# A change to a kernel

A Trainium2 kernel in raw Bass. Each change is traced through the code before it is run; then its result is given, and at the end why.

## The inputs

From the reference program:

~~~python
D_MODEL = 2048
BATCH = 1
SEQ = 256
DEPTH = 2
CHUNK = 64
N_A_LAYERS = DEPTH // 2
N_B_LAYERS = DEPTH - N_A_LAYERS
MEM_LEN = 256
MEM_HEADS = 4
MEM_WIDTH = D_MODEL // 4
MEM_HEAD_DIM = MEM_WIDTH // MEM_HEADS
MAIN_WIDTH = D_MODEL - MEM_WIDTH
SSM_HEAD_DIM = 64
SSM_HEADS = MAIN_WIDTH // SSM_HEAD_DIM
SSM_GROUPS = 4
SSM_STATE = 128
CONV_WIDTH = 4
SSM_CONV_DIM = MAIN_WIDTH + 2 * SSM_GROUPS * SSM_STATE
IN_A_WIDTH = MAIN_WIDTH + SSM_CONV_DIM + SSM_HEADS + MEM_WIDTH
DT_MIN = 1e-3
DT_MAX = 1e-1
ATTN_HEAD_DIM = 64
ATTN_HEADS = MAIN_WIDTH // ATTN_HEAD_DIM
KV_HEADS = 4
WINDOW = 128
WINDOW_CHUNKS = WINDOW // CHUNK
ROPE_THETA = 10000.0
IN_B_WIDTH = MAIN_WIDTH + MEM_WIDTH
KV_WIDTH = 2 * KV_HEADS * ATTN_HEAD_DIM
PEER_HEADS = 8
PEER_KEYS = 128
PEER_EXPERTS = PEER_KEYS * PEER_KEYS
PEER_QUERY_DIM = 128
PEER_TOPK = 16
PEER_BLOCK = 128
DEEPNORM_ALPHA = (2.0 * DEPTH) ** 0.25
DEEPNORM_BETA = (8.0 * DEPTH) ** -0.25
LN_EPS = 1e-5
RMS_EPS = 1e-5
~~~

The reference program's inputs, by name, type and shape:

~~~text
x: float32 [1, 256, 2048]
mem: float32 [1, 256, 2048]
positions: int32 [1, 256]
w_in_a: float32 [1, 2048, 4632]
conv_w: float32 [1, 4, 2560]
conv_b: float32 [1, 2560]
dt_bias: float32 [1, 24]
a_log: float32 [1, 24]
d_skip: float32 [1, 24]
ssm_norm_g: float32 [1, 1536]
w_kv_shared: float32 [2048, 512]
w_in_b: float32 [1, 2048, 2048]
attn_sinks: float32 [1, 24]
w_mem_kv: float32 [2, 2048, 1024]
w_out: float32 [2, 2048, 2048]
ln_g: float32 [2, 2, 2048]
ln_b: float32 [2, 2, 2048]
peer_wq: float32 [2, 2048, 1024]
peer_subkeys: float32 [2, 8, 2, 128, 64]
peer_u: float32 [2, 16384, 2048]
peer_v: float32 [2, 16384, 2048]
~~~

## The kernel

This version passes the check below. Parts that the changes do not touch are left out, as marked.

~~~python
import itertools
import concourse.bass as bass
from concourse import mybir
F32 = mybir.dt.float32
F32R = mybir.dt.float32r
U32 = mybir.dt.uint32
I32 = mybir.dt.int32
BF16 = mybir.dt.bfloat16
ALU = mybir.AluOpType
ACT = mybir.ActivationFunctionType
AX = mybir.AxisListType
P = 128
TOK = 256
NT = TOK // P
D = 2048
KC = D // P
# ... lines 17 to 20 left out
QX = 4
CQ = KC // QX
# ... lines 23 to 121 left out
    def __init__(self, eng, sem, settled=None):
        self.settled = settled
        self.eng, self.sem, self.n = eng, sem, 0
# ... lines 125 to 140 left out
def build(nc, dram):
    ctxs = []
    def sem(name):
        c = nc.semaphore(name)
        ctxs.append(c)
        return c.__enter__()
# ... lines 147 to 158 left out
    xh, xl = xx[:, :, 0, :], xx[:, :, 1, :]
# ... lines 160 to 173 left out
    iota = sb("iota", [P, P], F32)[:, :]
# ... lines 175 to 207 left out
    lcon = A(28560, 3, P)
    dtw = A(28944, KC, SSM_HEADS)
    dts = A(29328, 12, 48)
    nrm = A(1536, 4, TOK)
    ident_in = A(29904, P)
    ysq = A(0, 2, GC, TOK)
    tri_r = nc.alloc_sbuf_tensor_at("tri_r", [P, 2, P], F32R, offset=arena_at + 4 * 26256)
    adt_r = nc.alloc_sbuf_tensor_at("adt_r", [P, 2, 48], F32R, offset=arena_at + 4 * 26512)
    dtw_f = nc.alloc_sbuf_tensor_at("dtw_r", [P, (KC + 2) * 2 * SSM_HEADS], F32R, offset=arena_at + 4 * 9360)
    dtw_r = dtw_f[:, :].rearrange("p (c w h) -> p c w h", w=2, h=SSM_HEADS)
    dt_c = A(29904, TOK)
    ident_b, later_b = A(26608, P // 2, dt=BF16), A(26672, P // 2, dt=BF16)
    ssb = A(0, 3, 4, TOK)
    pt = A(3072, 2, 2, 2 * TOK)
    asm = A(5120, 3, 5, 4)
    proj1 = A(9360, S_INB, TOK)
    kdup = A(21648, KV_HEADS, TOK)
    vn1 = A(22672, NT, TOK)
    rcon = A(23184, 3 * P + SEEN)
    vn1_mid = A(27920, 4 * 64)
    cs = A(24080, 2, TOK)
    rtmp = A(24592, 2, 2, TOK)
    posi = A(25616, TOK, dt=I32)
    ang = A(25872, 8, TOK)
    kvt_all = A(0, S_MEM, TOK)
    vn_spill = A(4096, 2, 512)
    xn = A(0, NT, D)
    xt = A(4096, KC, TOK)
    lnst = A(20200, NT, 4, 6)
    lnmv = A(20300, NT, 8)
    qt = A(8192, PEER_H, TOK)
    subk = A(10240, PEER_H, KEYS)
    sc = A(12288, UNITS, 2, KEYS)
    sw = A(16384, 2, 2, KEYS)
    top_v = A(16896, 2, TOPK)
    top_i = A(16928, 2, TOPK, dt=U32)
    top_f = A(16960, 2, TOPK)
    cand = A(16992, 2, TOPK, TOPK)
    best_v = A(17504, TOPK)
    best_i = A(17520, 3, TOPK, dt=U32)
    best_f = A(17568, 2, TOPK)
    pick = A(17600, 2 * TOPK, TOPK)
    sel = A(18112, 3, UNITS * TOPK)
    gsm = A(18880, 2, UNITS)
    gsm_s = par[:, R_EPS + 1:R_EPS + 2]
    rep = A(18944, P)
    idx_f = A(19072, P)
    h_kept = A(0, KEPT, ND)
    gate_of = A(KEPT * ND, S_EXP - KEPT, ND)
    gbuf = [A(S_EXP * ND + j * D, D) for j in range(SLOTS)]
    xrep = A(S_EXP * ND + SLOTS * D, D)
    vacc, y_tile, low_t = xrep, xrep, gbuf[0]
    gate_s = sel_t[:, 0, 0:PAIRS]
    gate_t = par[:, R_DTB:R_DTB + ND]
    raw_full = [sem(f"raw_full{j}") for j in range(RAW_SLABS)]
    half_in = sem("half_in")
    hi_ready, lo_ready, piece_used = sem("hi_ready"), sem("lo_ready"), sem("piece_used")
    evac_done, cross_out, fold_done = sem("evac_done"), sem("cross_out"), sem("fold_done")
    consts_in, l0_in, subk_in, l1_in = (sem(n) for n in ("consts_in", "l0_in", "subk_in", "l1_in"))
    memx_in = [sem(f"memx_in{q}") for q in range(QX)]
    eps_set, ident_loaded = sem("eps_set"), sem("ident_loaded")
    xh_ready, x_ready = sem("xh_ready"), sem("x_ready")
    vtr_ready, vn_ready, spill_done = sem("vtr_ready"), sem("vn_ready"), sem("spill_done")
    conv_done, silu_done = sem("conv_done"), sem("silu_done")
    dt_ready, dtx_ready, dte_ready, dtl_in, dtl_ready = (
        sem(n) for n in ("dt_ready", "dtx_ready", "dte_ready", "dtl_in", "dtl_ready"))
    adt_ready, cs_ready, cs_evac = sem("adt_ready"), sem("cs_ready"), sem("cs_evac")
    cb_ready, cbm_ready = sem("cb_ready"), sem("cbm_ready")
    cbo_ready = sem("cbo_ready")
    xst_ready, xdt_ready = sem("xst_ready"), sem("xdt_ready")
    row_ready, ex_ready, m_ready = (sem(n) for n in ("row_ready", "ex_ready", "m_ready"))
    dtwh_ready, dtw_ready = sem("dtwh_ready"), sem("dtw_ready")
    dtc_ready, dtc_evac = sem("dtc_ready"), sem("dtc_evac")
    adth_ready, adtr_ready = sem("adth_ready"), sem("adtr_ready")
    y_ready, y_done = sem("y_ready"), sem("y_done")
    ysq_ready, ms_ready, rms_ready, cat_ready = (sem(n) for n in ("ysq_ready", "ms_ready", "rms_ready", "cat_ready"))
    s_ready, negm_ready, p_ready, pn_ready = (sem(n) for n in ("s_ready", "negm_ready", "p_ready", "pn_ready"))
    pt_ready, pt_evac, o_ready, o_evac = (sem(n) for n in ("pt_ready", "pt_evac", "o_ready", "o_evac"))
    acth_ready, actl_ready, act_ready = sem("acth_ready"), sem("actl_ready"), sem("act_ready")
    ident_ready = sem("ident_ready")
# ... lines 288 to 293 stand in the diff
    gd_ready, ge_ready, sel_ready, selt_ready, selt_evac = (
        sem(n) for n in ("gd_ready", "ge_ready", "sel_ready", "selt_ready", "selt_evac"))
    onehot_ready, hot_ready, g_ready, g_evac, g_mul = (
        sem(n) for n in ("onehot_ready", "hot_ready", "g_ready", "g_evac", "g_mul"))
    h_stored = [sem(f"h_stored{j}") for j in range(HOUT)]
    h_loaded = [sem(f"h_loaded{j}") for j in range(BODY)]
    trig_in, trig_ready, cossin_ready = sem("trig_in"), sem("trig_ready"), sem("cossin_ready")
    rot_ready, rope_done, kdup_ready, kdup_evac = (sem(n) for n in ("rot_ready", "rope_done", "kdup_ready", "kdup_evac"))
    vtr1_ready, vn1_ready = sem("vtr1_ready"), sem("vn1_ready")
    out_done = sem("out_done")
    xr_ready, xr_evac = sem("xr_ready"), sem("xr_evac")
    sidx_ready, rep_ready, idx_ready = sem("sidx_ready"), sem("rep_ready"), sem("idx_ready")
    gath_in = [sem(f"gath_in{j}") for j in range(SLOTS)]
    slot_free, vacc_ready = sem("slot_free"), sem("vacc_ready")
    gs_ready, hid_ready, hidg_ready = sem("gs_ready"), sem("hid_ready"), sem("hidg_ready")
    low_moved, up_moved = sem("low_moved"), sem("up_moved")
    dup_ready, xz_ready = sem("dup_ready"), sem("xz_ready")
    act_own, dve_own, dve_settled = sem("act_own"), sem("dve_own"), sem("dve_settled")
    w_in, u_in, v_in = dram["w"], dram["u"], dram["v"]
    u_rows, v_rows = dram["urows"], dram["v"].rearrange("c p d -> (c p) d")
    h_dram, spill = dram["h"], dram["spill"]
    ATT = [[(0, m) for m in range(2)], [(0, m) for m in range(2)] + [(1, c) for c in range(MC)]]
    ATT0 = [0, 2]
    def both_heads(s):
        return ssb[:, s, :, :].rearrange("p (a b) c -> p a (b c)", a=2)
    def normalised(layer, g):
        return sum(2 if swa else 1 for swa, _ in (ATT[0] + ATT[1])[:ATT0[layer] + g + 1])
    def with_sink(s, u):
        r, late = u // 2, u % 2
        return both_heads(s)[:, r, LATE_SINK:EARLY_AT] if late else both_heads(s)[:, r, EARLY_AT:EARLY_SINK + 1]
    def raw_piece(p):
        return raw[:, p // 2 % RAW_SLABS, p % 2 * PC:(p % 2 + 1) * PC]
    block_cm = nc.Block()
    block = block_cm.__enter__()
    @block.sync
    def _(sp):
        def slab(src, p):
            n = p // 2
            if n >= RAW_SLABS:
                sp.wait_ge(lo_ready, 2 * (n - RAW_SLABS) + 2)
            sp.dma_start(raw[:, n % RAW_SLABS, :], src).then_inc(raw_full[n % RAW_SLABS], 16)
        def stream(row0, p0, n):
            for k in range(n):
                slab(w_in[row0 + k, :, :], p0 + 2 * k)
        def queries(layer, row, p0):
            stream(row, p0, RAW_SLABS)
            sp.wait_ge(x_ready, QX * (3 if layer == 0 else 5))
            sp.dma_start(subk[:, :, :], dram["subk"][layer, :, :, :]).then_inc(subk_in, 16)
            sp.dma_start(rep, dram["rep"]).then_inc(subk_in, 16)
            stream(row + RAW_SLABS, p0 + 2 * RAW_SLABS, S_WQ - RAW_SLABS)
        def load_x(name, q):
            sp.dma_start(in_raw[:, q * CQ:(q + 1) * CQ, :], dram[name][:, q * CQ:(q + 1) * CQ, :])\
                .then_inc(memx_in[q], 16)
        load_x("memT", 0)
        sp.dma_start(raw[:, 0, 0:PC], w_in[0, :, 0:PC]).then_inc(raw_full[0], 16)
        load_x("memT", 1)
        sp.dma_start(ident_in, dram["ident"]).then_inc(ident_loaded, 16)
        load_x("memT", 2)
        sp.dma_start(raw[:, 0, PC:], w_in[0, :, PC:]).then_inc(half_in, 16)
        load_x("memT", 3)
        stream(1, 2, 1)
        for dst, name in ((iota, "iota"), (par[:, C_CONVW:C_COLS], "cols")):
            sp.dma_start(dst, dram[name]).then_inc(consts_in, 16)
        sp.dma_start(par[:, 0:R_END], dram["rows"].partition_broadcast(P)).then_inc(consts_in, 16)
        sp.dma_start(lcon[:, 0:2, :], dram["tri"]).then_inc(l0_in, 16)
        sp.dma_start(dtw[:, :, :], dram["dtw"]).then_inc(l0_in, 16)
        stream(2, 4, S_MEM // 2 - 2)
        for q in range(QX):
            sp.wait_ge(x_ready, q + 1)
            load_x("xT", q)
        stream(S_MEM // 2, S_MEM, S_MEM // 2)
        stream(S_MEM, P_INA, RAW_SLABS)
        sp.wait_ge(vn_ready, 4)
        sp.dma_start(spill[:, 0:1024], kvt_all[:, 8:12, :]).then_inc(spill_done, 16)
        sp.dma_start(spill[:, 1024:2048], vn_spill[:, :, :]).then_inc(spill_done, 16)
        stream(S_MEM + RAW_SLABS, P_INA + 2 * RAW_SLABS, S_INA + S_OUT - RAW_SLABS)
        queries(0, S_MEM + S_INA + S_OUT, P_WQ0)
        def experts(layer, u0, v0):
            row0 = layer * S_EXP
            def store(k):
# ... lines 374 to 399 left out
        sp.wait_ge(x_ready, QX * 4)
# ... lines 401 to 408 left out
        for q in range(QX):
            sp.wait_ge(xta_ready, 3 * 8 + 2 * (q + 1))
            sp.wait_ge(xtd_ready, 3 * 8 + 2 * (q + 1))
            sp.dma_start(dram["out"][:, q * CQ:(q + 1) * CQ, :], xt[:, q * CQ:(q + 1) * CQ, :]).then_inc(out_done, 16)
        sp.wait_ge(out_done, 16 * QX)
    @block.scalar
    def _(act):
# ... lines 416 to 458 left out
        def high_quarter(n, q):
            act.wait_ge(memx_in[q], 16 * (n + 1))
            nc.scalar.activation(xh[:, q * CQ:(q + 1) * CQ, :], in_raw[:, q * CQ:(q + 1) * CQ, :],
                                 ACT.Copy).then_inc(xh_ready, 1)
# ... lines 463 to 492 left out
        def norm(n, p_end, p_next):
            if n < 3:
                hi(p_next, 0)
            for q in range(QX) if n % 2 else ():
# ... lines 497 to 501 left out
            nc.scalar.activation(lnmv[:, :, 2:3], lnmv[:, :, 1:2], ACT.Sqrt, bias=epsc,
                                 scale=ALPHA * ALPHA).then_inc(std_ready, 1)
            act.wait_ge(rstd_ready, n + 1)
            for b, e in XN_PARTS:
                summed = (y_tile[:, b * 512:e * 512] if n % 2
                          else ps[:, b:e, :].rearrange("p a b -> p (a b)"))
                nc.scalar.activation(xn[:, 0, b * 512:e * 512], summed,
                                     ACT.Identity, bias=lnmv[:, 0, 4:5], scale=lnmv[:, 0, 3:4]).then_inc(xn0_ready, 1)
            if n < 3:
                hi(p_next + 2, 2)
            for q in range(QX):
                b = 2 * q
                act.wait_ge(xtr_ready, 8 * n + b + 1)
                for c in (2 * b, 2 * b + 1):
                    gain, shift = C_LN + 2 * n * KC + c, C_LN + (2 * n + 1) * KC + c
                    nc.scalar.activation(xt[:, c, :], ps[:, b, (c % 2) * TOK:(c % 2 + 1) * TOK], ACT.Identity,
                                         bias=par[:, shift:shift + 1], scale=par[:, gain:gain + 1])\
                        .then_inc(xta_ready, 1)
                if n < 3:
                    act.wait_ge(xta_ready, 8 * n + 2 * (q + 1))
                    act.wait_ge(xtd_ready, 8 * n + 2 * (q + 1))
                    nc.scalar.activation(xh[:, q * CQ:(q + 1) * CQ, :], xt[:, q * CQ:(q + 1) * CQ, :],
                                         ACT.Copy).then_inc(xh_ready, 1)
# ... lines 525 to 756 left out
    def _(pe):
# ... lines 758 to 763 left out
        def slab_t(piece, slab, par_, s4, first=False, x_from=None, then=None, lone=False, t0=0, side_t0=None):
# ... lines 765 to 769 left out
            for e in range(2):
                j = (2 * s4 + e) % RING
                pe.wait_ge(lo_ready, piece + (e + 1))
                for k in range(KC // 2):
                    kc = e * (KC // 2) + k
                    if x_from is not None and kc % CQ == 0:
                        pe.wait_ge(x_ready, x_from + kc // CQ + 1)
                    w_hi, w_lo = (w[:, j, k * P:(k + 1) * P] for w in (wh, wl))
                    mm(both, w_hi, xx[:, kc, :, t0:], kc == 0, False, skip_group_check=True)
                    last = mm(side, w_lo, xh[:, kc, t0:], False, kc == KC - 1, skip_group_check=True)
# ... lines 780 to 784 left out
        def t_stage(p0, t0, n, x_count, closed=True, second=None):
            lead = t0 == 0
            for s in range(2):
                if lead and s == 1:
                    pe.wait_ge(ident_ready, 1)
                slab_t(p0 + 2 * s, t0 + s, s, s, first=lead, x_from=QX * (x_count - 1) if s == 0 else None,
# ... lines 791 to 840 left out
        def inject(bank):
            t = bank // 4
            for k in range(4):
                out = ps[:, bank, k * P:(k + 1) * P]
                x_h, x_l = (x[:, bank % 4 * 4 + k, t * P:(t + 1) * P] for x in (xh, xl))
# ... lines 846 to 912 left out
        def to_dims(n):
            for b in range(8):
                for k, (first, _) in enumerate(XN_PARTS):
# ... lines 916 to 930 left out
        def swa_scores(c, bank):
            kv = 2 * c // (ATT_HEADS // KV_HEADS)
            (q0, k0), (q1, k1) = ((proj1[rows, Q_SWA + c, :], kdup[rows, kv, :]) for rows in (slice(0, 64), slice(64, P)))
# ... lines 934 to 954 left out
        def outs(layer, k, bank, free):
# ... lines 956 to 960 left out
            if swa:
                kv = 2 * c // (ATT_HEADS // KV_HEADS)
                of = slice(kv * 64, kv * 64 + 64)
# ... lines 964 to 978 left out
        def scores(layer, h, t0):
# ... lines 980 to 984 left out
            for t in range(NT):
                for half in range(2):
                    rows = slice(64 * half, 64 * half + 64)
# ... lines 988 to 990 left out
        def queries(layer, p0, t0, x_count):
            for k in range(S_WQ):
# ... lines 993 to 995 left out
                slab_t(p0 + 2 * k, t0 + k, k % 2, k, x_from=QX * (x_count - 1) if k == 0 else None, then=then,
                       lone=k == 0)
        def experts(layer, u0, v0, t0):
# ... lines 999 to 1024 left out
            for b in range(4):
                for c in range(4):
                    for r in range(2):
                        last = mm(ps[r * NS:(r + 1) * NS, 2 + b, c * P:(c + 1) * P], xt[:, 4 * b + c, 0:NS], ident,
# ... lines 1029 to 1063 left out
        for c in range(KC):
            if c % CQ == 0:
                pe.wait_ge(x_ready, QX + c // CQ + 1)
            w = dtw_f[:, c * 2 * SSM_HEADS:c * 2 * SSM_HEADS + P]
            mm(ps[:, 6, 0:TOK], w, xh[:, c, :], c == 0, False)
            last = mm(ps[:, 6, 0:TOK], w, xl[:, c, :], False, c == KC - 1)
            if c == CQ - 1:
# ... lines 1071 to 1182 left out
                for t in range(NT):
                    for c in range(2):
                        nc.tensor.transpose(ps[:, 6, t * TOK + c * P:t * TOK + (c + 1) * P],
                                            proj1[:, 2 + c, t * P:(t + 1) * P], ident)
                for c in range(2):
                    last = nc.tensor.transpose(ps[0:64, 7, c * P:(c + 1) * P], proj1[:, 2 + c, 64:P], ident)
                last.then_inc(vtr1_ready, 1)
            for n in ropes_at(k):
                c = rope_chunk(n)
                if n == 0:
                    pe.wait_ge(l1_in, 64)
                if n >= 2:
                    pe.wait_ge(rope_done, n)
                pe.wait_ge(evac_done, T_INB + c + 1)
                mm(ps[:, ROT_BANK[min(n, 2)], 0:TOK], rcon[:, 0:P], proj1[:, c, :], True, True).then_inc(rot_ready, 1)
            if k == SLAB_KDUP:
                pe.wait_ge(rope_done, 2)
                for h in range(KV_HEADS):
                    mm(ps[:, 4 + h // 2, h % 2 * TOK:(h % 2 + 1) * TOK], rcon[:, (1 + h % 2) * P:(2 + h % 2) * P], proj1[:, h // 2, :],
                       True, True).then_inc(kdup_ready, 1)
        n0 = ATT0[1]
        def group_scores(g, bank):
            if g >= 1:
                pe.wait_ge(negm_ready, n0 + g)
            if g < 2:
                pe.wait_ge(evac_done, T_INB + Q_MEM + 2 * g + 2)
                mem_scores(1, g, bank)
            else:
                pe.wait_ge(rope_done, g + 1)
                swa_scores(g - 2, bank)
        for k in range(S_INB):
            g = k - SLAB_GROUP
            def then(e, k=k, g=g):
                if e == 0 and g == 1:
                    pe.wait_ge(kdup_evac, KV_HEADS // 2)
                    pe.wait_ge(vn1_ready, 2)
                if e == 0 and g >= 1:
                    turns(1, g - 1)
                if e == 0 and g >= 0:
                    group_scores(g, 2)
                if e == 1:
                    if g >= 1:
                        outs(1, g - 1, 6, n0 + g - 1)
                    beside_inb(k)
            slab_t(P_INB + 2 * k, T_INB + k, k % 2, k, x_from=3 * QX if k == 0 else None, then=then, lone=k == 0)
        g = S_INB - SLAB_GROUP
        fold(T_INB + S_INB - 1, 1)
        turns(1, g - 1)
        group_scores(g, 2)
        outs(1, g - 1, 6, n0 + g - 1)
        beside_inb(S_INB)
        pe.wait_ge(evac_done, T_INB + S_INB)
        pe.wait_ge(rope_done, g + 2)
        swa_scores(g - 1, 0)
        pe.wait_ge(negm_ready, n0 + g + 1)
        inject(2)
        inject(3)
        turns(1, g)
        outs(1, g, 6, n0 + g)
        pe.wait_ge(negm_ready, n0 + g + 2)
        inject(0)
        inject(1)
        turns(1, g + 1)
        outs(1, g + 1, 7, n0 + g)
        inject(4)
        inject(5)
        pe.wait_ge(o_evac, n0 + g + 1)
        inject(6)
        pe.wait_ge(o_evac, 16)
        inject(7)
        n_stage(2, P_OUT1, S_OUT + S_EXP, S_OUT, injected=True)
        to_dims(2)
        queries(1, P_WQ1, T_WQ1, 5)
        experts(1, P_U1, P_V1, T_U1)
        to_dims(3)
    @block.gpsimd
    def _(pool):
        def gather(rows_of, n, j):
            if n >= SLOTS:
                pool.wait_ge(slot_free, n - (SLOTS - 1))
# ... lines 1263 to 1270 stand in the diff
            pool.wait_ge(idx_ready, layer + 1)
            for j in range(PAIRS):
                gather(u_rows, base + j, j)
            for j in range(PAIRS):
                gather(v_rows, base + PAIRS + j, j)
                if j == SLOTS - 1:
                    pool.wait_ge(slot_free, base + PAIRS)
                    nc.gpsimd.memset(vacc[NS:P, :], 0.0).then_inc(vacc_ready, 1)
                    pool.wait_ge(vacc_ready, layer + 1)
    @block.vector
    def _(dve):
        own = Chain(dve, dve_own, dve_settled)
        v = nc.vector
        def lo(p, j):
            dve.wait_ge(hi_ready, p + 1)
            v.tensor_tensor(wl[:, j, :], raw_piece(p), wh[:, j, :].bitcast(F32), ALU.subtract).then_inc(lo_ready, 1)
        def ahead(p0):
            for n in range(AHEAD):
                lo(p0 + n, n)
        def split_t(p0, n, done=0):
            for p in range(p0 + done, p0 + 2 * n):
                lo(p, p % RING)
        def low_x(src, n):
            for q in range(QX):
                low_quarter(src, n, q)
        def low_quarter(src, n, q):
            part = slice(q * CQ, (q + 1) * CQ)
            dve.wait_ge(xh_ready, QX * n + q + 1)
            v.tensor_tensor(xl[:, part, :], src[:, part, :], xh[:, part, :].bitcast(F32), ALU.subtract)\
                .then_inc(x_ready, 1)
        def act_low(src, chunk, low_of, high_of):
            dve.wait_ge(acth_ready, chunk + 1)
            v.tensor_tensor(low_of, src, high_of.bitcast(F32), ALU.subtract).then_inc(actl_ready, 1)
        def split_n(p0, c0, n, source):
            for i in range(n // 2):
                for s in range(2):
                    for e in range(2):
                        lo(i * RING + (p0 + 2 * s + e), 2 * s + e)
                    act_low(source(i, s), i * 2 + (c0 + s), act_l[:, s, :], act_h[:, s, :])
        def top(layer, k, bank):
            swa, c = ATT[layer][k]
            g = ATT0[layer] + k
            s = g % 3
            if k >= 3:
                dve.wait_ge(pt_ready, g - 2)
            if swa:
                sink = par[:, R_SINK + 2 * c:R_SINK + 2 * c + 2].unsqueeze(2).broadcast_to([P, 2, 2])
                own.mark(v.tensor_copy(both_heads(s)[:, :, LATE_SINK:EARLY_SINK + 1:EARLY_SINK], sink))
            dve.wait_ge(s_ready, g + 1)
            flat = both_heads(s)
            mx, negm = (asm[:, s, n, :] for n in (0, 1))
            if swa:
                mask = rcon[:, 3 * P:].unsqueeze(1).broadcast_to([P, 2, SEEN])
                own.link(v.scalar_tensor_tensor(out=flat[:, :, LATE_AT:EARLY_SINK], in0=ps[:, bank:bank + 2, 0:SEEN],
                                                scalar=64 ** -0.5, in1=mask, op0=ALU.mult, op1=ALU.add))
                of = mx.rearrange("p (a b) -> p b a", a=2)
                own.mark(v.tensor_reduce(of[:, 1, :], flat[:, :, LATE_SINK:EARLY_AT], AX.X, ALU.max))
                own.link(v.tensor_reduce(of[:, 0, :], flat[:, :, EARLY_AT:EARLY_SINK + 1], AX.X, ALU.max))
            else:
                own.link(v.tensor_scalar(flat, ps[:, bank:bank + 2, :], MEM_D ** -0.5, None, ALU.mult))
                own.link(v.tensor_reduce(mx, ssb[:, s, :, :], AX.X, ALU.max))
            v.tensor_scalar(negm, mx, -1.0, None, ALU.mult).then_inc(negm_ready, 1)
        def normalise(layer, k):
            g = ATT0[layer] + k
            s = g % 3
            den = asm[:, s, 2, :]
            dve.wait_ge(p_ready, g + 1)
            dve.wait_ge(act_own, att_own(layer, k))
            own.link(v.reciprocal(den, den))
            if ATT[layer][k][0]:
                of, flat = den.rearrange("p (a b) -> p a b", a=2), both_heads(s)
                late, early = flat[:, :, LATE_AT:EARLY_AT], flat[:, :, EARLY_AT:EARLY_SINK]
                v.tensor_tensor(late, late, of[:, :, 1:2].broadcast_to([P, 2, LATE]), ALU.mult).then_inc(pn_ready, 1)
                v.tensor_tensor(early, early, of[:, :, 0:1].broadcast_to([P, 2, P]), ALU.mult).then_inc(pn_ready, 1)
                return
            v.tensor_tensor(ssb[:, s, :, :], ssb[:, s, :, :], den.unsqueeze(2).broadcast_to([P, 4, TOK]),
                            ALU.mult).then_inc(pn_ready, 1)
        def att_own(layer, g):
            n = 1
            for l, groups in enumerate(ATT):
                n += 2 * SSM_HEADS * l
                for k, (swa, _) in enumerate(groups):
                    n += 3
                    if (l, k) == (layer, g):
                        return n
        def norm(n, p_end, p_next):
            if n < 3:
                lo(p_next, 0)
            def summed(k):
                if k == NORM_BANKS:
                    dve.wait_ge(piece_used, p_end)
                else:
                    dve.wait_ge(bank_ready, NORM_BANKS * n + k + 1)
            for half in range(2):
                for k in range(4) if n % 2 == 0 else ():
                    t, q = k // 2, 2 * half + k % 2
                    summed(4 * half + k)
                    own.mark(v.bn_stats(out=lnst[:, t, q, :], in_=ps[:, 4 * t + q, :]))
                for q in (2 * half, 2 * half + 1) if n % 2 else ():
                    upper = y_tile[NS:P, q * 512:(q + 1) * 512]
                    dve.wait_ge(up_moved, 2 * (n - 1) + q + 1)
                    own.link(v.tensor_tensor(upper, upper, ps[NS:P, q, :], ALU.add))
                    own.mark(v.bn_stats(out=lnst[:, 0, q, :], in_=y_tile[:, q * 512:(q + 1) * 512]))
                    summed(2 * q + 1)
                    own.mark(v.bn_stats(out=lnst[:, 1, q, :], in_=ps[:, 4 + q, :]))
            own.sync()
            for t in range(NT):
                own.mark(v.bn_aggr(out=lnmv[:, t, 0:2], in_=lnst[:, t, :, :].rearrange("p a b -> p (a b)")))
            own.sync()
            v.tensor_scalar(lnmv[:, :, 5:6], lnmv[:, :, 0:1], -1.0, None, ALU.mult).then_inc(var_ready, 1)
            dve.wait_ge(std_ready, n + 1)
            own.link(v.reciprocal(lnmv[:, :, 3:4], lnmv[:, :, 2:3]))
            own.link(v.tensor_scalar(lnmv[:, :, 3:4], lnmv[:, :, 3:4], ALPHA, None, ALU.mult))
            dve.wait_ge(var_ready, n + 1)
            v.tensor_tensor(lnmv[:, :, 4:5], lnmv[:, :, 5:6], lnmv[:, :, 3:4], ALU.mult).then_inc(rstd_ready, 1)
            for b, e in XN_PARTS:
                v.tensor_scalar(xn[:, 1, b * 512:e * 512], ps[:, 4 + b:4 + e, :].rearrange("p a b -> p (a b)"),
                                lnmv[:, 1, 0:1], lnmv[:, 1, 3:4], ALU.subtract, ALU.mult).then_inc(xn1_ready, 1)
            for q in range(QX):
                b = 2 * q + 1
                dve.wait_ge(xtr_ready, 8 * n + b + 1)
                for c in (2 * b, 2 * b + 1):
# ... lines 1393 to 1404 stand in the diff
            def low(n):
                for _ in range(n):
                    k = next(at_piece)
                    lo(w0 + k, k % RING)
            low(WQ_LOWS)
            s0, s1 = sw[:, 0], sw[:, 1]
            sums, left = (cand[:, k].rearrange("p a b -> p (a b)") for k in range(2))
            pairs = pick.rearrange("p (w k) a -> p w k a", w=2)
            def gathered(n):
                dve.wait_ge(gath_in[n % SLOTS], 16 * (n // SLOTS + 1))
                return gbuf[n % SLOTS]
            def dot():
                j = next(at_dot)
                if j == 0:
                    dve.wait_ge(xr_evac, 4 * (layer + 1))
                rows_u = gathered(2 * PAIRS * layer + j)
                v.scalar_tensor_tensor(out=rows_u, in0=rows_u, scalar=1.0, in1=xrep, op0=ALU.mult, op1=ALU.mult,
                                       accum_out=hid[:, j:j + 1]).then_inc(slot_free, 1)
            def unit(i):
                head, tail = i < UNITS, i > 0
                fills = UNIT_FILL[i] if head else UNIT_TAIL
                done = slice((i - 1) * TOPK, i * TOPK)
                def fill(gap):
                    for work in fills[gap]:
                        if work == "L":
                            low(1)
                        else:
                            dot()
                    own.sync()
                if head:
                    if i < PEER_H:
                        dve.wait_ge(sc_evac, PEER_H * layer + i + 1)
                    own.mark(v.tensor_copy(s0, sc[:, i, :, :]))
                if tail:
                    own.mark(v.max_index(best_i[:, 0, 8:16], best_v[:, 8:16], left))
                fill(0)
                if tail:
                    own.mark(v.tensor_scalar(best_i[:, 1, :], best_i[:, 0, :], 4, None, ALU.logical_shift_right))
                    own.mark(v.tensor_scalar(best_i[:, 2, :], best_i[:, 0, :], TOPK - 1, None, ALU.bitwise_and))
                if head:
                    for t in range(2):
                        own.mark(v.max(top_v[:, t, 0:8], s0[:, t, :]))
                fill(1)
                if tail:
                    own.mark(v.tensor_copy(best_f, best_i[:, 1:3, :]))
                    own.mark(v.tensor_scalar(sel[:, 2, done], best_v, best_v[:, 0:1], None, ALU.subtract))
                if head:
                    for t in range(2):
                        own.mark(v.max_index(top_i[:, t, 0:8], top_v[:, t, 0:8], s0[:, t, :]))
                        own.mark(v.match_replace(out=s1[:, t, :], in_to_replace=top_v[:, t, 0:8],
                                                 in_values=s0[:, t, :], imm_value=NEG))
                fill(2)
                if tail:
                    own.mark(v.tensor_tensor(pick, best_f.rearrange("p w k -> p (w k)").unsqueeze(2)
                                             .broadcast_to([P, 2 * TOPK, TOPK]),
                                             iota[:, 0:TOPK].unsqueeze(1).broadcast_to([P, 2 * TOPK, TOPK]),
                                             ALU.is_equal))
                if head:
                    for t in range(2):
                        own.mark(v.max(top_v[:, t, 8:16], s1[:, t, :]))
                fill(3)
                if tail:
                    own.mark(v.tensor_tensor(pairs, pairs, top_f.unsqueeze(2).broadcast_to([P, 2, TOPK, TOPK]),
                                             ALU.mult))
                if head:
                    own.mark(v.tensor_tensor(cand[:, 0], top_v[:, 0, :].unsqueeze(2).broadcast_to([P, TOPK, TOPK]),
                                             top_v[:, 1, :].unsqueeze(1).broadcast_to([P, TOPK, TOPK]), ALU.add))
                    for t in range(2):
                        own.mark(v.max_index(top_i[:, t, 8:16], top_v[:, t, 8:16], s1[:, t, :]))
                fill(4)
                if tail:
                    own.mark(v.tensor_reduce(sel[:, 0:2, done], pairs, AX.X, ALU.add))
                if head:
                    own.mark(v.max(best_v[:, 0:8], sums))
                fill(5)
                if head:
                    own.mark(v.tensor_copy(top_f, top_i))
                    own.mark(v.max_index(best_i[:, 0, 0:8], best_v[:, 0:8], sums))
                    own.mark(v.match_replace(out=left, in_to_replace=best_v[:, 0:8], in_values=sums, imm_value=NEG))
                    if i == PEER_H:
# ... lines 1485 to 1500 left out
            v.tensor_copy(gsm[:, 0, 0:1], iota[:, 0:1]).then_inc(gd_ready, 1)
# ... lines 1502 to 1513 left out
            def gate_kept(q):
# ... lines 1515 to 1517 left out
                part = h_kept[:, :, 4 * q:4 * q + 4]
                v.tensor_tensor(part, part, ps[:, 2 + q % 4, :].rearrange("p (t i) -> p i t", t=4)[:, 0:KEPT, :],
                                ALU.mult).then_inc(g_mul, 1)
            def spread(q):
                if q >= 2:
                    dve.wait_ge(g_ready, q + (layer * QUADS - 1))
                quad = slice(4 * q, 4 * q + 4)
                v.tensor_tensor(hot[:, q % 2], iota.unsqueeze(1).unsqueeze(1).broadcast_to([P, 2, 4, P]),
# ... lines 1526 to 1540 left out
            v.tensor_copy(gsm_s, iota[:, 0:1]).then_inc(hid_ready, 1)
# ... lines 1542 to 1583 left out
        low_quarter(in_raw, 0, 0)
        lo(P_MEM, 0)
        low_quarter(in_raw, 0, 1)
        dve.wait_ge(ident_loaded, 16)
        v.tensor_copy(ident_r, ident_in).then_inc(ident_ready, 1)
        low_quarter(in_raw, 0, 2)
        lo(P_MEM + 1, 1)
        low_quarter(in_raw, 0, 3)
# ... lines 1592 to 1595 left out
        v.tensor_tensor(dtw_r[:, 0:KC, 1, :], dtw[:, :, :], dtw_r[:, 0:KC, 0, :].bitcast(F32), ALU.subtract).then_inc(dtw_ready, 1)
# ... lines 1597 to 1641 left out
        for p in range(RING, 2 * S_INA):
# ... lines 1643 to 1668 left out
            if k == A_ADT + 2:
                dve.wait_ge(adth_ready, 1)
                v.tensor_tensor(adt_r[:, 1, :], dts[:, 6, :], adt_r[:, 0, :].bitcast(F32), ALU.subtract).then_inc(adtr_ready, 1)
# ... lines 1672 to 1722 left out
        v.tensor_copy(dts[:, 10, 0:1], iota[:, 0:1]).then_inc(cat_ready, 1)
# ... lines 1724 to 1730 left out
        def trig(part):
            if part == 0:
# ... lines 1733 to 1737 left out
            if part == 1:
# ... lines 1739 to 1742 left out
            if part == 2:
# ... lines 1744 to 1795 left out
def shape_constants():
# ... lines 1797 to 1799 left out
    iota = np.broadcast_to(k, (P, P))
# ... lines 1801 to 1818 left out
    return ident.astype(f), iota.astype(f), rows_rep.astype(f), tris, rcon, inv[k % 32]
def kernel(x, mem, positions, w_in_a, conv_w, conv_b, dt_bias, a_log, d_skip, ssm_norm_g, w_kv_shared, w_in_b,
# ... lines 1821 to 1841 left out
    ident, iota, rows_rep, tris, rcon, freq = shape_constants()
# ... lines 1843 to 1852 left out
    arrays = {
        "w": w, "u": u, "urows": np.asarray(peer_u).reshape(-1, D), "v": np.asarray(peer_v).reshape(-1, P, 2 * PC),
        "ident": ident, "iota": iota, "rep": rows_rep, "tri": tris, "rcon": rcon, "cols": par_cols,
# ... lines 1856 to 1874 left out
~~~

## The check

Each version is built for the chip and then run in the instruction-level simulator with its race detector on. The run must end, and the outputs must be finite and agree with the reference within bounds. A version can fail by a data race, a semaphore race, a deadlock, NaN or inf, wrong values, a read of memory that it has not written, or a refusal by the build. The simulator fills memory that was never written with NaN and refuses most reads of bytes that still belong to an earlier tile.

## Change 1, to the kernel above

~~~diff
--- before.py
+++ after.py
@@ -288,6 +288,7 @@
     bank_ready = sem("bank_ready")
     var_ready, std_ready, rstd_ready = sem("var_ready"), sem("std_ready"), sem("rstd_ready")
     xn0_ready, xn1_ready = sem("xn0_ready"), sem("xn1_ready")
+    pool_low = sem("pool_low")
     xtr_ready, xta_ready = sem("xtr_ready"), sem("xta_ready")
     xtd_ready = sem("xtd_ready")
     sc_ready, sc_evac = sem("sc_ready"), sem("sc_evac")
@@ -1263,8 +1264,18 @@
             pool.indirect_dma_start(out=gbuf[n % SLOTS], out_offset=None, in_=rows_of,
                                     in_offset=bass.IndirectOffsetOnAxis(ap=idx[:, j:j + 1], axis=0))\
                 .then_inc(gath_in[n % SLOTS], 16)
+        def low_halves(n):
+            for k, q in enumerate((1, 3)):
+                part = slice(q * CQ, (q + 1) * CQ)
+                pool.wait_ge(xh_ready, QX * (n + 2) + q + 1)
+                nc.gpsimd.tensor_tensor(xl[:, part, :], xt[:, part, :], xh[:, part, :].bitcast(F32), ALU.subtract)\
+                    .then_inc(pool_low, 1)
+        low_halves(0)
         for layer in range(2):
             base = 2 * PAIRS * layer
+            if layer:
+                low_halves(1)
+                low_halves(2)
             pool.wait_ge(evac_done, (T_U0, T_U1)[layer])
             nc.gpsimd.memset(xx[:, :, :, 0:NS].bitcast(F32), 0.0).then_inc(xz_ready, 1)
             pool.wait_ge(xz_ready, layer + 1)
@@ -1393,12 +1404,16 @@
                     gain, shift = C_LN + 2 * n * KC + c, C_LN + (2 * n + 1) * KC + c
                     v.tensor_scalar(xt[:, c, :], ps[:, b, (c % 2) * TOK:(c % 2 + 1) * TOK], par[:, gain:gain + 1],
                                     par[:, shift:shift + 1], ALU.mult, ALU.add).then_inc(xtd_ready, 1)
-                if n < 3 and q >= 1:
-                    low_quarter(xt, n + 2, q - 1)
+                if n < 3 and q == 1:
+                    low_quarter(xt, n + 2, 0)
                 if n < 3 and q == 2:
                     lo(p_next + 1, 1)
             if n < 3:
-                low_quarter(xt, n + 2, QX - 1)
+                dve.wait_ge(pool_low, 2 * n + 1)
+                v.tensor_copy(lnmv[:, 0, 7:8], iota[:, 0:1]).then_inc(x_ready, 1)
+                low_quarter(xt, n + 2, 2)
+                dve.wait_ge(pool_low, 2 * n + 2)
+                v.tensor_copy(lnmv[:, 0, 7:8], iota[:, 0:1]).then_inc(x_ready, 1)
                 lo(p_next + 2, 2)
         def experts(layer, w0, v0, c0):
             at_piece, at_dot = itertools.count(AHEAD), itertools.count()
~~~

### Trace

1. Hunks in order.
- `pool_low = sem("pool_low")`: one new semaphore.
- GpSimd: `low_halves(n)` subtracts `xh` from `xt` into `xl` for quarters 1 and 3, waits on `xh_ready`, and increments `pool_low`. It is called with 0 before the loop, and with 1 and 2 at the start of the trip `layer == 1`.
- Vector `norm`: `low_quarter(xt, n + 2, 0)` stays at q == 1. The call for quarter 1 at q == 2 and the one at q == 3 go.
- Vector tail: wait `pool_low` at 2n+1, dummy copy to `lnmv[:, 0, 7:8]` with `x_ready` +1, quarter 2, wait at 2n+2, a second dummy copy with +1, then the unchanged `lo(p_next + 2, 2)`.

2. Count of `x_ready`. CQ = 16/4 = 4. Each norm with n < 3 formerly added four increments. It now adds quarter 0, copy, quarter 2, copy, again four. For n = 0 the values are 9, 10, 11, 12; for n = 1, 13 to 16; for n = 2, 17 to 20. Value 10 follows `pool_low >= 1`, so it stands for quarter 1. Value 12 follows `pool_low >= 2` and stands for quarter 3. PE's `pe.wait_ge(x_ready, x_from + kc // CQ + 1)` therefore still meets quarters in the order 0, 1, 2, 3. All these increments remain on VectorE, a strict FIFO engine by the Trainium skill's TensorE page, so no second engine feeds `x_ready`.

3. Count of `pool_low`. Calls n = 0, 1, 2 add two each, giving 2, 4, 6. The waits are 1, 2; 3, 4; 5, 6. Can another increment meet wait 2n+1? Only GpSimd increments it, quarter 1 before quarter 3 in one queue. The call for n+1 waits for `xh_ready` values that ACT reaches only in the next norm. At n = 3 neither side runs. The counts match.

4. GpSimd's source waits. `pool.wait_ge(xh_ready, QX * (n + 2) + q + 1)` is 10 and 12 for n = 0, 14 and 16 for n = 1, 18 and 20 for n = 2. `low_quarter` called with n+2 uses the same formula. Is `xt` complete then? Quarter q holds chunks 4q to 4q+3, the first two written by ACT and the last two by VectorE. Before making `xh`, ACT waits `xta_ready >= 8 * n + 2 * (q + 1)` and `xtd_ready` at the same value. For n = 0, q = 1 that is 4 and 4, both pairs of quarters 0 and 1. `xh_ready` comes after both waits and is attached to the `xh` write, so both inputs are ordered by chain.

5. Old readers of `xl`. Could GpSimd overwrite `xl` while PE still reads it in a matmul or `inject`? ACT reaches `xh_ready` only after `act.wait_ge(xtr_ready, 8 * n + b + 1)`, which comes from PE's `to_dims(n)` after those matmuls. The skill says matmuls start and complete in program order. GpSimd inherits that through `xh_ready`, the same chain that protects ACT's own overwrite of `xh`.

6. Later users. PE reads `xl` after `x_ready`. For quarters 1 and 3 that increment sits on a VectorE copy issued behind the `pool_low` wait, and `pool_low` is attached to the GpSimd instruction. The GPSIMD page says completion means the writes have landed in SBUF. Later overwrites of `xt` or `xh`, and VectorE's own later arena writes such as `asm`, come after these waits too.

7. The neighbouring GpSimd memset. It covers `xx[:, :, :, 0:NS]`, which overlaps `xl`. In layer 0, `pool.wait_ge(evac_done, T_U0)` follows the query matmuls, which waited for all four quarters, so the earlier subtractions have completed. In layer 1 the same holds after `low_halves(2)` through T_U1. Each Q7 core also keeps to its own 16 partitions, and no subtraction reads across cores. The warning about Pool instructions that read another core's partitions has no target.

8. Could the queue jam? `low_halves(0)` stands first and needs only ACT's norm-0 progress. The layer-0 memset needs T_U0, later than norm 0. Layer-0 gathers end with `slot_free` from VectorE's expert work, which precedes norm 1. Then GpSimd reaches `low_halves(1)`, for norm 1; `low_halves(2)` serves norm 2; the layer-1 memset needs T_U1, later still. VectorE at the norm-0 tail waits on GpSimd, whose input needs `xtd_ready` up to 8; all eight increments were issued before the tail. ACT's `hi(p_next + 2, 2)` is issued before its quarter loop. No cycle appears.

9. Legality. `xl`, `xt`, `xh` are SBUF views: three dims, equal shapes [128, 4, 256], no PSUM, so GpSimd may use them. The dtypes are those VectorE had: F32R output, two F32 inputs. Elementwise GpSimd computes in fp32, and the difference is the same operation. The port shared with VectorE costs time only.

10. The dummy target. `lnmv` starts at 20300 with 8 words per t, so column 7 of t = 0 is word 20307. Printed norm code uses columns 0 to 5 only. `iota` arrived with `consts_in` long before; it is loaded once at the start, though the wait itself is not printed. Who else could use the word then? The query buffers end at 19072 + 128 = 19200, and SP loads `subk` and `rep` only after `x_ready` 12, which is behind the second copy. The gathers wait for `idx_ready`, later again.

11. The two copies write one word with no semaphore between them. Is that a race? Both are on VectorE with `low_quarter(xt, n + 2, 2)` between them, and nothing reads the word. The DRAIN warning concerns a read after a write on the same engine; here there is only write after write, behind a full instruction of 1024 elements. The Trainium skill does not say that such writes can swap. This leaves some uncertainty about the detector.

12. Weighing. Semaphore totals, data chains and queue order all close. The riskiest new access is GpSimd's write of `xl` quarters 1 and 3, read by PE; `dve.wait_ge(pool_low, 2 * n + 1)` and its 2n+2 twin, ahead of the `x_ready` copies, close it. The remaining doubts are the unsynchronised rewrite of `lnmv` column 7 and the F32R output on GpSimd. The forecast is that the version passes.

Verdict before the run: it passes the check (chance of passing: 80 in 100).

### Result

The version failed with a data race.

~~~text
RaceCondition: Single-core race (core 0)
WRITE(arena_49) without proper synchronization with prior op WRITE(arena_49) which is DVE instruction #382, but this WRITE is only synchronized with DVE instructions through #381.
Prior Instruction I-21869 : DVE TensorCopy wait:S[pool_low]>=1 out=[dt.float32@arena_49_set+20307:[[30720, 128], [1, 1]]] in=[dt.float32@iota_60_set:[[128, 128], [1, 1]]]  update:S[x_ready]++1
Current Instruction I-21873 : DVE TensorCopy wait:S[pool_low]>=2 out=[dt.float32@arena_49_set+20307:[[30720, 128], [1, 1]]] in=[dt.float32@iota_60_set:[[128, 128], [1, 1]]]  update:S[x_ready]++1
~~~

## Trying a fix

The current instruction, I-21873, is the second dummy copy of norm 0 (`pool_low` at 2). The prior write, I-21869, is the first (`pool_low` at 1) and is DVE #382; the current one is synchronized only through #381. Both write `lnmv[:, 0, 7:8]`, word 20300 + 7 = 20307. Step 11 saw the shared word but wrongly let queue order and the intervening `low_quarter` stand for a wait. The added second `v.tensor_copy` set this off. A repair can show VectorE the first copy's completion. Waiting for `x_ready` at QX * (n + 2) + 3, 11 here, counts quarter 0, the copy and quarter 2. Another `lnmv` column would rest on left-out uses. The same line serves all three norms.

~~~diff
--- before.py
+++ after.py
@@ -1414,4 +1414,5 @@
                 low_quarter(xt, n + 2, 2)
                 dve.wait_ge(pool_low, 2 * n + 2)
+                dve.wait_ge(x_ready, QX * (n + 2) + 3)
                 v.tensor_copy(lnmv[:, 0, 7:8], iota[:, 0:1]).then_inc(x_ready, 1)
                 lo(p_next + 2, 2)
~~~

The new wait covers the first copy's own increment, so the rewrite of word 20307 is ordered. The values 11, 15 and 19 are reached by VectorE instructions already issued, and the next increment follows the wait, so neither a deadlock nor a miscount is expected. Between norms PE's waits on `x_ready` likely carry the order back to VectorE. A hidden fault in the later GpSimd subtractions remains the main risk. Chance of passing: 86 in 100.

The patched version passed the check.

The simulator run, not one on a chip, confirms that the added wait cures the reported race. Count 11 also covers quarter 2, one step beyond the first copy, which the reported race did not need. A wait for 10 placed before `low_quarter(xt, n + 2, 2)` would also cover the first copy, and quarter 2's increment would then be ordered after that wait; this was not run. GpSimd's subtractions stay as the change put them. The order between norms was a guess at left-out lines; the run raised no objection to it.

## Why change 1 failed

The rule comes from the message: two writes of the same bytes on VectorE need a wait that covers the first, or an explicit drain, between them; queue order alone does not count. Before the change the four `x_ready` increments sat on `low_quarter` calls that wrote separate quarters of `xl`, so they shared no bytes.

The wait on `pool_low` reaches back through GpSimd's `xh_ready` wait and ACT's `xtd_ready` wait only to VectorE's last `xt` write, issued before the first copy.

On a chip the pair does no harm: both copies write the same `iota` column, so either order leaves the same bytes, and no printed line reads the word. Only the checker objects.

The trace in hindsight. Step 11 found the exact pair, then dismissed it with "here there is only write after write, behind a full instruction of 1024 elements". The question to ask was whether any wait covers the first copy. In norm 0, following `pool_low` 2 back gives `xh_ready` 12, then `xtd_ready` 8, and ends before that copy. `x_ready`, the only semaphore the copy raises, was not waited on by VectorE between the two; the patched version waits on it there. The kernel's own style was a warning: `dve.wait_ge(var_ready, n + 1)` makes VectorE wait for its own instruction.

Step 12 listed the rewrite as a remaining doubt yet forecast a pass.

Step 7 is too broad in "Each Q7 core also keeps to its own 16 partitions": cores are counted from the operand's start, and `vacc[NS:P, :]` starts at NS. The printed `pool.wait_ge(vacc_ready, layer + 1)` orders that memset before later GpSimd work. The counts in steps 2 to 4 hold.

To carry over. When dummy instructions are added only to raise a semaphore, check their output bytes as well: two on VectorE with the same target need a wait or an explicit drain that covers the first, or the race detector rejects them even if the bytes are identical and unread.
